# A change to a kernel

A Trainium2 kernel in Tile. Each change is traced through the code before it is run; then its result is given, and at the end why.

## The inputs

From the reference program:

~~~python
D_MODEL = 1024
BATCH = 1
SEQ = 128
DEPTH = 2
DEC_BATCH = 1
DEC_SEQ = 1024
PAST_LEN = 128
GRID_W = 64
POS_BASE = 10000.0
EPS = 1e-6
D_FF = 4 * D_MODEL
MIX_WIDTH = D_MODEL
N_MOD = 6
S5_CH = 3 * MIX_WIDTH // 4
S5_GROUP = 16
S5_GROUPS = S5_CH // S5_GROUP
S5_STATE = 64
DT_MIN = 1e-3
DT_MAX = 1e-1
FNET_CH = MIX_WIDTH - S5_CH
FNET_GROUPS = 4
FNET_GW = FNET_CH // FNET_GROUPS
POOL_WINDOWS = (2, 4, 8, 16)
POOL_GROUPS = len(POOL_WINDOWS)
POOL_CH = MIX_WIDTH // 2
POOL_GW = POOL_CH // POOL_GROUPS
GMLP_CH = MIX_WIDTH - POOL_CH
GMLP_HEADS = 4
GMLP_HD = GMLP_CH // GMLP_HEADS
GMLP_CHUNK = 128
kernel_name = "hybrid_s5_fnet_pool_gmlp_diffusion_step"
F32 = jnp.float32
~~~

The reference program's inputs, by name, type and shape:

~~~text
x_prompt: float32 [1, 128, 1024]
x_sample: float32 [1, 1024, 1024]
state_l0_s5_re: float32 [1, 2, 48, 64]
state_l0_s5_im: float32 [1, 2, 48, 64]
c: float32 [1, 1024]
c_ctx: float32 [1024]
l0_w_mod: float32 [1024, 6144]
l0_b_mod: float32 [6144]
l0_g_mix_pre: float32 [1024]
l0_g_mix_post: float32 [1024]
l0_g_ff_pre: float32 [1024]
l0_g_ff_post: float32 [1024]
l0_w_ff1: float32 [1024, 4096]
l0_w_ff2: float32 [4096, 1024]
l0_w_in: float32 [1024, 1024]
l0_w_out: float32 [1024, 1024]
l0_s5_lambda_re: float32 [2, 48, 64]
l0_s5_lambda_im: float32 [2, 48, 64]
l0_s5_log_dt: float32 [2, 48]
l0_s5_b_re: float32 [2, 48, 64, 16]
l0_s5_b_im: float32 [2, 48, 64, 16]
l0_s5_c_re: float32 [2, 48, 16, 64]
l0_s5_c_im: float32 [2, 48, 16, 64]
l0_s5_d: float32 [768]
l0_s5_w_glu: float32 [768, 768]
l0_s5_b_glu: float32 [768]
l0_fnet_w: float32 [4, 64, 64]
l0_fnet_b: float32 [4, 64]
l1_w_mod: float32 [1024, 6144]
l1_b_mod: float32 [6144]
l1_g_mix_pre: float32 [1024]
l1_g_mix_post: float32 [1024]
l1_g_ff_pre: float32 [1024]
l1_g_ff_post: float32 [1024]
l1_w_ff1: float32 [1024, 4096]
l1_w_ff2: float32 [4096, 1024]
l1_w_in: float32 [1024, 1536]
l1_w_out: float32 [1024, 1024]
l1_pool_w: float32 [4, 128, 128]
l1_pool_scale: float32 [512]
l1_gmlp_ln_g: float32 [512]
l1_gmlp_ln_b: float32 [512]
l1_gmlp_ws: float32 [4, 128, 128]
l1_gmlp_bs: float32 [4, 128]
~~~

## The kernel

This version passes the check below. Parts that the changes do not touch are left out, as marked.

~~~python
import math
from contextlib import ExitStack
import numpy as np
import concourse.bass as bass
import concourse.tile as tile
from concourse import mybir
F32 = mybir.dt.float32
FR = mybir.dt.float32r
I32 = mybir.dt.int32
BF16 = mybir.dt.bfloat16
AF = mybir.ActivationFunctionType
ALU = mybir.AluOpType
PSUM = bass.MemoryType.PSUM
D = 1024
NT = 9
EPS = 1e-6
G = 384
# ... lines 18 to 20 left out
NQ = 48
# ... lines 22 to 27 left out
TB = 3
# ... lines 29 to 33 left out
        self.K, self.names, self.n = K, names, 0
    def tile(self, shape, dtype, name=None, tag=None, bufs=None):
        self.n += 1
        return slot(self.K, self.names[(self.n - 1) % len(self.names)], shape, dtype, name)
def slot(K, n, shape, dtype=F32, name=None):
    return K.slab.tile(shape, dtype, name=name or n, tag=n)
class Acts:
    def __init__(self, K):
        self.K, self.t = K, {}
# ... lines 43 to 48 left out
def stage_tile(K, name="st"):
    return K.wst.tile([128, 8 * YC], F32, name=name, tag="st")
SLAB = [f"A{n}" for n in range(16)] + [f"W{n}" for n in range(8)] + [f"R{n}" for n in range(8)] + ["Y0", "Y1", "T"]
def ap_of(t, off, dims):
    return bass.AP(tensor=t.tensor, offset=t.offset + off, ap=[list(t.ap[0])] + [list(d) for d in dims])
def load_unit(K, src, n=1024, tags=("wh", "wl")):
    nc = K.nc
    st = stage_tile(K)
    nc.sync.dma_start(st[:, :n], src)
    wh = K.whp.tile([128, 1024], FR, name="wh", tag=tags[0])
    wl = K.wlp.tile([128, 1024], FR, name="wl", tag=tags[1])
# ... lines 60 to 62 left out
def mm3(nc, ps, sh, sl, mh, ml, start, stop, shared=False):
    nc.tensor.matmul(ps, sh, mh, start=start, stop=False, skip_group_check=shared)
    nc.tensor.matmul(ps, sh, ml, start=False, stop=False, skip_group_check=shared)
    nc.tensor.matmul(ps, sl, mh, start=False, stop=stop, skip_group_check=shared)
def bank(K, name, tags=None):
    tags = tags or K.bank_tags
    tag, bufs = tags[K.turn % len(tags)]
    K.turn += 1
    return K.psum.tile([128, 512], F32, name=name, tag=tag, bufs=bufs)
def mod_chunk(K, layer, ch):
    nc = K.nc
    ps = K.psum.tile([128, 512], F32, name="pmod", tag=K.mod_tag, bufs=2)
    sts = []
    for h in range(4):
        pool, tag = K.mod_pools[K.mod_turn % len(K.mod_pools)]
        K.mod_turn += 1
        st = stage_tile(K, "mst") if tag == "st" else pool.tile([128, 1024], F32, name="mst", tag=tag)
        nc.sync.dma_start(st[:, :1024], K.A[f"w_mod{layer}"][ch, :, h])
        sts.append((h, st))
        if len(sts) < K.mod_gather:
            continue
        for m, st in sts[::-1]:
            for k in range(2):
                kb = 2 * m + k
                j = kb % 4
                nc.tensor.matmul(ps[32 * j:32 * j + 32, :], K.csil[:, kb, :], st[:, 512 * k:512 * k + 512],
                                 start=kb < 4, stop=kb >= 4, skip_group_check=True)
# ... lines 90 to 93 left out
def mod_cols(K, layer, piece, post, plus, half, out):
    nc = K.nc
    mrow = mod_chunk(K, layer, 2 * piece + half)
# ... lines 97 to 99 left out
    bias = K.vec[layer]["b_mod"][:, 8 * piece + 4 * half:8 * piece + 4 * half + 4]
    nc.vector.tensor_reduce(out, ap_of(pc, 0, [(128, 4), (1, 2), (32, 4)]), axis=mybir.AxisListType.X, op=ALU.add)
    nc.vector.tensor_tensor(out, out, bias[:, :, None].to_broadcast([128, 4, 2]), op=ALU.add)
    if post is not None:
        nc.vector.scalar_tensor_tensor(out, out, plus, post[:, 4 * half:4 * half + 4, None].to_broadcast([128, 4, 2]),
                                       op0=ALU.add, op1=ALU.mult)
def mod_gate(K, layer, piece, post, half, dst):
# ... lines 107 to 109 left out
    mod_cols(K, layer, piece, post, 0.0, half, g)
# ... lines 111 to 113 left out
    nc.sync.dma_start(dst[:, 512 * half:512 * half + 512].rearrange("s (k n) -> k s n", n=128), row[:8, :128])
def mod_jobs(K, wanted):
    jobs = []
    for layer, name, piece, what in wanted:
        if name[0] == "g":
            out = K.tc.dram_tile([2, D], F32, name=f"gate{layer}_{piece}")
        else:
            out = K.const.tile([128, 8, 2], F32, name=f"mc{layer}_{piece}")
        K.mod[layer][name] = out
        post = K.vec[layer][what] if what else None
        for half in range(2):
            if name[0] == "g":
                jobs.append(lambda a=(K, layer, piece, post, half, out): mod_gate(*a))
            else:
                o = out[:, 4 * half:4 * half + 4]
                jobs.append(lambda a=(K, layer, piece, post, 1.0, half, o): mod_cols(*a))
    return jobs
def rms_scales(K, ys):
    nc, v = K.nc, K.nc.vector
    n = len(ys)
# ... lines 134 to 148 stand in the diff
def act_tiles(K, g):
    if K.actp is None:
        return K.made.group(g)
    ts = [K.actp.tile([128, 8, G], FR, name=n, tag=n) for n in ("ah", "al")]
    return [[t[:, kb] for kb in range(8)] for t in ts]
def transpose_group(K, g, xn, scale, shift, diag=None):
    nc = K.nc
    ah, al = act_tiles(K, g)
    for kb in range(8):
        ps = bank(K, "ptr", K.side_tags)
        for i in range(3):
            x = xn[i][:, 128 * kb:128 * kb + 128]
# ... lines 161 to 165 left out
        tmp = K.small.tile([128, G], F32, name="tmp", tag="tmp", bufs=TB)
        for lo, hi, s in group_streams(g):
            nc.scalar.activation(tmp[:, lo:hi], ps[:, lo:hi], AF.Identity, scale=scale[:, kb, s:s + 1],
                                 bias=shift[:, kb, s:s + 1])
        if kb % 8 in AHA:
            nc.scalar.activation(ah[kb], tmp, AF.Copy)
        else:
            nc.vector.tensor_copy(ah[kb], tmp)
        nc.vector.tensor_tensor(al[kb], tmp, ah[kb].bitcast(F32), op=ALU.subtract)
    return ah, al
def mm_cm(K, g, act, w, ps, kbs=range(8)):
    ah, al = act
    wh, wl = w
    for kb in kbs:
        s = slice(128 * kb, 128 * kb + 128)
        mm3(K.nc, ps[:, :G], wh[:, s], wl[:, s], ah[kb], al[kb], kb == 0, kb == 7)
def mm_tm(K, i, act, w, ps):
    ah, al = act
    c = slice(128 * i, 128 * i + 128)
    for kb in range(8):
        wh, wl = w[kb // 2]
        s = slice(512 * (kb % 2), 512 * (kb % 2) + 512)
        K.nc.tensor.matmul(ps, ah[kb][:, c], wh[:, s], start=kb == 0, stop=False)
        K.nc.tensor.matmul(ps, ah[kb][:, c], wl[:, s], start=False, stop=False)
        K.nc.tensor.matmul(ps, al[kb][:, c], wh[:, s], start=False, stop=kb == 7)
def build(tc, A):
    nc = tc.nc
    K = Ctx()
    K.tc, K.nc, K.A = tc, nc, A
    K.actp = None
    K.turn = K.mod_turn = 0
    K.mod_gather = 1
    with ExitStack() as top:
        K.const = top.enter_context(tc.tile_pool(name="const", bufs=1))
        K.small = top.enter_context(tc.tile_pool(name="small", bufs=2))
        vec = K.const.tile([128, A["vec"].shape[1]], F32, name="vec")
        nc.sync.dma_start(vec, A["vec"])
        cst = K.const.tile([128, A["cst"].shape[1]], F32, name="cst")
        nc.sync.dma_start(cst, A["cst"])
        K.ident = cst[:, 0:128]
        K.delta = cst[:, 128:144]
        K.cst = cst
        K.vec = []
        o = 16
        for layer in range(2):
            d = {}
            for name, n in VEC[layer]:
                d[name] = vec[:, o:o + n]
                o += n
            K.vec.append(d)
        csil = K.const.tile([128, 8, 32], F32, name="csil")
# ... lines 217 to 222 stand in the diff
        K.whp = top.enter_context(tc.tile_pool(name="whp", bufs=4, reuse_waits="tile"))
        K.wlp = top.enter_context(tc.tile_pool(name="wlp", bufs=4, reuse_waits="tile"))
        K.mod = [{}, {}]
        gd, yd = layer0_scan(K)
        K.psum = top.enter_context(tc.tile_pool(name="psum", bufs=1, space=PSUM, reuse_waits="tile"))
        K.bank_tags, K.side_tags = [("s0", 1), ("s1", 1), ("s2", 1)], [("t", 2)]
        K.actp = None
        K.slab = top.enter_context(tc.tile_pool(name="slab", bufs=1, reuse_waits="tile"))
        for n in SLAB:
            slot(K, n, [128, 1152], F32, "spare")
        slot(K, "E", [128, D], F32, "spare")
        mix = glu(K, gd, yd)
        for layer in range(2):
            xq = mixer_out(K, layer, mix)
            hd, hp = ff_up(K, layer, xq, K.late if layer == 0 else ())
# ... lines 238 to 240 left out
def layer0_scan(K):
    tc, nc, A = K.tc, K.nc, K.A
    v = nc.vector
    with ExitStack() as ph:
        K.bank_tags, K.side_tags = [("m", 2), ("y", 2)], [("e", 2)]
        modp = ph.enter_context(tc.tile_pool(name="modp", bufs=2))
        K.mod_row = lambda: modp.tile([128, 512], F32, name="mrow", tag="mrow")
        K.mod_tag = "m"
        K.mod_pools = [(K.whp, "wh"), (K.wlp, "wl")]
# ... lines 250 to 254 left out
        with ExitStack() as pa:
            K.psum = pa.enter_context(tc.tile_pool(name="psum_z", bufs=1, space=PSUM, reuse_waits="tile"))
# ... lines 257 to 259 left out
            with tc.tile_pool(name="io", bufs=1, reuse_waits="tile") as io:
                with tc.tile_pool(name="preptmp", bufs=1, side="right") as tmp:
                    s5_params(K, prep, tmp)
                    xsv = A["x_sample"].rearrange("(c s) d -> s c d", s=8)
                    xsd = K.xs.rearrange("(c s) d -> s c d", s=8)
                    def xtile(t):
                        return io.tile([128, D], F32, name=f"x{t}", tag=f"x{t % 6}")
                    for t in range(3, 6):
                        io.tile([128, D], F32, name="spare", tag=f"x{t}")
# ... lines 269 to 274 left out
                    def load(g):
                        for t in range(3 * g, 3 * g + 3):
                            if g:
                                xn.append(xtile(t))
# ... lines 279 to 282 left out
                    posr = tmp.tile([128, 512], F32, name="posr")
                    def normed(g):
                        if g == 0:
                            pp = bank(K, "ppos", [("p", 2)])
                            nc.tensor.matmul(pp, tab[:, 512:640], tab[:, 0:512], start=True, stop=True)
                            nc.scalar.activation(posr, pp, AF.Copy)
                        for t in range(3 * g, 3 * g + 3):
                            if t == 8:
                                continue
                            x = xn[t]
                            pp = bank(K, "ppos", [("p", 2)])
                            nc.tensor.matmul(pp, tab[:, 640 + 128 * t:768 + 128 * t], tab[:, 0:512],
                                             start=True, stop=True)
                            v.tensor_tensor(x[:, 512:], x[:, 512:], pp, op=ALU.add)
                            v.tensor_tensor(x[:, :512], x[:, :512], posr, op=ALU.add)
                        for i, r in enumerate(rms_scales(K, xn[3 * g:3 * g + 3])):
                            K.last_diag = v.tensor_scalar(diag[3 * g + i], K.ident, r, None, op0=ALU.mult)
                    order = ExitStack()
                    order.enter_context(tc.manual_schedule(engines={nc.sync.engine}))
                    load(0)
                    normed(0)
                    jobs = mod_jobs(K, ((0, "sc1", 1, "g_mix_pre"), (0, "sh1", 0, None)))
                    K.mod_pools = [(K.wst, "st")] * 3 + [(io, f"x{t}") for t in range(3, 6)]
                    for half in range(2):
                        jobs[half]()
                        jobs[2 + half]()
                    K.mod_pools = [(K.whp, "wh"), (K.wlp, "wl")]
                    first = [6, 7, 0, 1]
# ... lines 311 to 335 left out
            S = K.S5
# ... lines 337 to 347 left out
            with tc.tile_pool(name="zt", bufs=2, side="right", reuse_waits="tile") as ztp:
# ... lines 349 to 386 left out
        K.psum = ph.enter_context(tc.tile_pool(name="psum_s", bufs=1, space=PSUM, reuse_waits="tile"))
        fn_scope = ph.enter_context(ExitStack())
        fp = fn_scope.enter_context(tc.tile_pool(name="fn", bufs=1, reuse_waits="tile"))
        with tc.tile_pool(name="s5", bufs=1, side="right", reuse_waits="tile") as s5:
# ... lines 391 to 424 left out
def fnet_jobs(K, fp, zbs, yd):
    nc, A = K.nc, K.A
# ... lines 427 to 437 left out
        ps = K.psum.tile([128, 512], F32, name="pab", tag="e", bufs=2)
# ... lines 439 to 442 left out
    def step(par, n):
        i = 2 * n + 1 - par
        if n == 0:
            for b in range(2):
                acc[b] = K.psum.tile([128, 512], F32, name=f"pacc{b}", tag="m", bufs=2)
        tab = K.whp.tile([128, 1024], FR, name="wh", tag="wh")
        st = stage_tile(K)[:, :1024]
        nc.sync.dma_start(st, A["dft_s"][i])
        nc.scalar.activation(tab, st, AF.Copy)
        ps = channels(i)
        ah = fp.tile([128, 512], FR, name="fah", tag="fah", bufs=1)
        al = fp.tile([128, 512], FR, name="fal", tag="fal", bufs=1)
        nc.scalar.activation(ah, ps, AF.Copy)
        v.tensor_tensor(al, ps, ah.bitcast(F32), op=ALU.subtract)
        for cs in range(2):
            cols = slice(256 * cs, 256 * cs + 256)
            th, tl = tab[:, 0:512][:, cols], tab[:, 512:1024][:, cols]
            for b in range(2):
                o = slice(256 * b + 128 * cs, 256 * b + 128 * cs + 128)
                mm3(nc, acc[b][:, cols], ah[:, o], al[:, o], th, tl, n == 0 and cs == 0, n == 3, True)
                if par == 0 and cs == 0:
                    for x in (ah, al):
                        nc.tensor.matmul(acc[b][:, 511:512], x[:, o].bitcast(F32), sign[:, (7 - i) // 2 % 2:(7 - i) // 2 % 2 + 1],
                                         start=False, stop=False, skip_group_check=True)
        if n < 3:
            return
        for b in range(2):
            raw = fp.tile([128, 512], F32, name="fraw", tag="fal", bufs=1)
            nc.scalar.activation(raw, acc[b], AF.Copy)
            if par == 0:
                even[b] = pm = fp.tile([128, 512], F32, name=f"fe{b}")
            else:
                pm = fp.tile([128, 512], F32, name="fo", tag="fah", bufs=1)
            sine = raw[:, 256:511]
            v.tensor_tensor(pm[:, 1:256], raw[:, 1:256], sine, op=ALU.add)
            v.tensor_tensor(pm[:, 257:512], raw[:, 1:256], sine, op=ALU.subtract)
            nc.scalar.activation(ap_of(pm, 0, [(256, 2)]), ap_of(raw, 0, [(511, 2)]), AF.Copy)
            if par == 0:
                continue
            ev = even[b]
            for h, (op, rop) in enumerate(((ALU.add, ALU.subtract), (ALU.subtract, ALU.add))):
                y = fp.tile([128, 512], F32, name="fy", tag="fy", bufs=1)
                v.tensor_tensor(y[:, 0:257], ev[:, 0:257], pm[:, 0:257], op=op)
                v.tensor_tensor(y[:, 511:256:-1], ev[:, 257:512], pm[:, 257:512], op=rop)
                nc.sync.dma_start(yd[b, :, 512 * h:512 * h + 512], y)
    def prompt():
        ps = channels(8)
# ... lines 490 to 507 left out
def glu(K, gd, yd):
    tc, nc, A = K.tc, K.nc, K.A
    v = nc.vector
    made = Acts(K)
    acts = [made.group(g) for g in range(3)]
    if True:
        where = Slots(K, *(f"R{n}" for n in range(8)), "Y0", "Y1", "T", "W7")
        gh, gl = [], []
        for g in range(3):
            for out, name in ((gh, "gh"), (gl, "gl")):
                parts = [where.tile([128, 3, G], FR, name) for _ in range(2)]
                out.append([parts[b // 3][:, b % 3] for b in range(6)])
        misc = slot(K, "E", [128, D], F32, "misc")
        ggs = slot(K, "W6", [128, 2, G], F32, "gg")
        for b in range(6):
            gt = stage_tile(K, "gt")
            nc.sync.dma_start(gt, gd[b])
            for g in range(3):
                for c0, view in nat(gt, g):
                    n = 8 * view.shape[1]
# ... lines 528 to 533 left out
        for b in range(2):
            yb = stage_tile(K, "gt")
            nc.sync.dma_start(yb[:, :1152], yd[b])
            for g in range(3):
                ps = bank(K, "pf", K.side_tags)
                nc.tensor.matmul(ps[:, :G], fw[:, b], yb[:, G * g:G * g + G], start=True, stop=True)
                bias = K.vec[0]["fnet_b"][:, b:b + 1]
                tmp = K.small.tile([128, G], F32, name="tmp", tag="tmp", bufs=TB)
                ah, al = acts[g]
                nc.scalar.activation(ah[6 + b], ps[:, :G], AF.Identity, bias=bias)
                v.tensor_scalar(tmp, ps[:, :G], bias, None, op0=ALU.add)
                v.tensor_tensor(al[6 + b], tmp, ah[6 + b].bitcast(F32), op=ALU.subtract)
        for o in range(6):
            wh, wl = load_unit(K, A["w_glu"][o], 768)
            for g in range(3):
                ps = bank(K, "pg")
                for kb in range(6):
                    s = slice(128 * kb, 128 * kb + 128)
                    mm3(nc, ps[:, :G], wh[:, s], wl[:, s], gh[g][kb], gl[g][kb], kb == 0, kb == 5)
                k = (3 * o + g) % 2
                sig = misc[:, G * k:G * k + G]
                nc.scalar.activation(sig, ps[:, :G], AF.Sigmoid, bias=K.vec[0]["b_glu"][:, o:o + 1])
# ... lines 556 to 558 left out
                ah, al = acts[g]
                nc.scalar.activation(ah[o], gg, AF.Copy)
                v.tensor_tensor(al[o], gg, ah[o].bitcast(F32), op=ALU.subtract)
    return acts
def norm_load(K, layer, which, s, t):
    gate = K.mod[layer]["gt1" if which == 0 else "gt2"]
    K.nc.sync.dma_start(t, gate[s:s + 1, :].to_broadcast([128, D]))
    return t
def add_normed(K, layer, which, gt, tiles, ys):
    nc, A = K.nc, K.A
    v = nc.vector
    last = layer == 1 and which == 1
    rs = [r for y in ys for r in rms_scales(K, [y])] if last else rms_scales(K, ys)
    xts = []
    for t, y in zip(tiles, ys):
        xt = stage_tile(K, "xr")[:, :D]
        xts.append(xt)
        if t == 8:
            nc.sync.dma_start(xt, A["x_prompt"] if layer == 0 and which == 0 else K.xpd)
        else:
            nc.sync.dma_start(xt, K.xs[128 * t:128 * t + 128, :])
        v.tensor_tensor(y, y, gt[int(t == 8)], op=ALU.mult)
    for t, y, xt, r in zip(tiles, ys, xts, rs):
        if last:
            out = A["out_p"] if t == 8 else A["out_s"][128 * t:128 * t + 128, :]
        else:
            out = K.xpd if t == 8 else K.xs[128 * t:128 * t + 128, :]
        v.scalar_tensor_tensor(y, y, r, xt, op0=ALU.mult, op1=ALU.add)
        nc.sync.dma_start(out, y)
    if last:
# ... lines 589 to 650 stand in the diff
    w = [[load_unit(K, A[f"w_out{layer}"][0, n]) for n in range(4)], []]
    whp, wlp = K.whp, K.wlp
    K.whp = K.wlp = Slots(K, *(f"W{n}" for n in range(8)))
    for n in range(4):
# ... lines 655 to 674 stand in the diff
    v = nc.vector
    hd = [tc.dram_tile([4, 128, 7, 512], F32, name=f"hd{layer}_{c}") for c in range(4)]
    hp = [tc.dram_tile([128, 8, 2, 2, 32], F32, name=f"hp{layer}_{c}") for c in range(4)]
    hp2, hs = Slots(K, "W3", "W4", "W5"), Slots(K, "R4", "R6")
    K.mod_row = lambda: hs.tile([128, 512], F32, "mrow")
    K.mod_tag = "t"
    K.mod_pools = [(Slots(K, "E"), "mst"), (K.wst, "st")]
    K.mod_gather = 2
    def pair(p):
        raw = []
        for n in range(2):
            st = stage_tile(K)
            nc.sync.dma_start(st[:, :1024], A[f"w_ff1_{layer}"][2 * p + n])
            raw += [st[:, 0:512], st[:, 512:1024]]
        a11, a12, a21, a22 = raw
        ps = {x: K.psum.tile([128, 2, 512], F32, name=f"pu{x}", tag=f"s{(k + p) % 3}", bufs=1)
              for k, x in enumerate("ABC")}
        ca, cb = slot(K, "W6", [128, 2, 2, 288], F32, "c"), slot(K, "W7", [128, 1152], F32, "c")
        u, u7 = cb[:, 576:1088], stage_tile(K, "u")[:, :512]
        w, half = {}, [None]
        def split(i, x):
            if half[0] is None:
                half[0] = [pl.tile([128, 1024], FR, name=n, tag=n) for pl, n in ((K.whp, "wh"), (K.wlp, "wl"))]
                w[i] = [t[:, :512] for t in half[0]]
            else:
                w[i] = [t[:, 512:] for t in half[0]]
                half[0] = None
            wh, wl = w[i]
            nc.scalar.activation(wh, x, AF.Copy)
            v.tensor_tensor(wl, x, wh.bitcast(F32), op=ALU.subtract)
        def weights(i):
            if i == 1:
                split(1, a11)
            elif i == 2:
                split(2, a12)
            elif i == 6:
                v.tensor_tensor(u, a21, a22, op=ALU.add)
                split(5, u)
                v.tensor_tensor(u, u, a11, op=ALU.add)
                split(6, u)
            elif i == 7:
                v.tensor_tensor(u7, a11, a21, op=ALU.add)
                split(7, u7)
            elif i == 3:
                v.tensor_tensor(u, u, a12, op=ALU.add)
                split(3, u)
            elif i == 4:
                split(4, a22)
        def product(x, i, start, js):
            if i not in w:
                weights(i)
            wh, wl = w[i]
            for j in js:
                h, l = xq[j][i]
                for kb in range(4):
                    s = slice(128 * kb, 128 * kb + 128)
                    mm3(nc, ps[x][:, j, :288], wh[:, s], wl[:, s], h[:, kb], l[:, kb], start and kb == 0, kb == 3, True)
# ... lines 732 to 734 left out
        def store_prompt(n, half, h):
            nc.sync.dma_start(hp[c][:, 2 * q + n, :, half], h[:, :, 256:288])
# ... lines 737 to 739 left out
        for ks in ((11, 22), (12, 21)):
            x = hp2.tile([128, 2, 2, 288], F32, "h")
            hh.update({k: x[:, n] for n, k in enumerate(ks)})
        def run(js):
            g = slice(js[0], js[-1] + 1)
            part = lambda x: ps[x][:, g, :288]
            def copied(x, k):
                nc.scalar.activation(cs[k][:, g], part(x), AF.Copy)
            def hidden(k, x, c):
                h = hh[k][:, g]
                v.tensor_tensor(h, part(x), cs[c][:, g], op=ALU.subtract)
                v.scalar_tensor_tensor(h, h, 0.0, h, op0=ALU.max, op1=ALU.mult)
            product("A", 1, True, js)
# ... lines 753 to 762 stand in the diff
            hidden(12, "C", 2)
            product("A", 4, False, js)
            h = hh[21][:, g]
            nc.scalar.activation(h, part("A"), AF.Relu)
            nc.scalar.activation(h, h, AF.Square)
        for js in ((0,), (1,)) if p == 0 else ((0, 1),):
            run(js)
        h11, h22, h12, h21 = (hh[k] for k in (11, 22, 12, 21))
# ... lines 771 to 781 left out
        rt = [hs.tile([128, 2, 512], F32, "hsum") for _ in range(2)]
# ... lines 783 to 795 left out
    K.mod_gather = 1
# ... lines 797 to 800 left out
def ff_down(K, layer, hd, hp):
    tc, nc, A = K.tc, K.nc, K.A
    v = nc.vector
    zq = {(a, b, n): slot(K, f"W{4 * a + 2 * b + n}", [128, 2, 512], F32, "z") for a in range(2) for b in range(2)
          for n in range(2)}
    zr = [slot(K, f"R{n}", [128, 2, 512], F32, "zr") for n in range(6)]
    zpr = slot(K, "R6", [128, 2, 512], F32, "zpr")
# ... lines 808 to 813 left out
    hraw = Slots(K, "A6", "A7", "A8")
    pp = Slots(K, "A9", "A10")
    up, up7 = Slots(K, "Y0", "Y1"), Slots(K, "T")
    w2p = Slots(K, *(f"A{n}" for n in range(11, 16)))
    loads = [0]
    def weight_tile():
        loads[0] += 1
        if loads[0] % 8 < 3:
            return stage_tile(K, "raw")[:, :1024].rearrange("p (q n) -> p q n", q=2)
        return w2p.tile([128, 2, 512], F32, "raw")
    turn = 0
    for c in range(4):
        nq = (2, 2 if c < 3 else 1)
        nb = 2 * sum(nq)
        hpt = stage_tile(K, "hpt")[:, :1024].rearrange("p (b n) -> p b n", b=8)
        nc.sync.dma_start(hpt[:, :nb], hp[c][:, :nb].rearrange("p b j h n -> p b (j h n)"))
        hph = pp.tile([128, 8, 128], FR, name="hph", tag="hph")
        hpl = pp.tile([128, 8, 128], FR, name="hpl", tag="hpl")
        nc.scalar.activation(hph[:, :nb], hpt[:, :nb], AF.Copy)
        v.tensor_tensor(hpl[:, :nb], hpt[:, :nb], hph[:, :nb].bitcast(F32), op=ALU.subtract)
        ppr = [K.psum.tile([128, 512], F32, name="ppr", tag="t", bufs=2) for _ in range(2)]
        us = [up.tile([128, 2, 512], F32, "u") for _ in range(2)]
# ... lines 836 to 843 left out
        for i in (5, 0, 6, 1, 7, 4, 3, 2):
            ps = []
            if i:
                for a in range(2):
                    ps.append(K.psum.tile([128, 2, 512], F32, name="pz", tag=f"s{turn % 3}", bufs=1))
                    turn += 1
            for s in range(2):
# ... lines 851 to 859 left out
                plain = {1: (0, 0), 2: (0, 1), 0: (1, 0), 4: (1, 1)}.get(i)
                w = quad(s, *plain) if plain else u
                wh = K.whp.tile([128, 1024], FR, name="wh", tag="wh").rearrange("p (q n) -> p q n", q=2)[:, :n]
                wl = K.wlp.tile([128, 1024], FR, name="wl", tag="wl").rearrange("p (q n) -> p q n", q=2)[:, :n]
                nc.scalar.activation(wh, w, AF.Copy)
                v.tensor_tensor(wl, w, wh.bitcast(F32), op=ALU.subtract)
                if plain:
                    o, k = plain
                    for q in range(n):
                        b = 4 * s + 2 * q + k
                        first = i in (1, 0) and s == 0 and q == 0
                        end = i in (2, 4) and s == 1 and q == n - 1
                        nc.tensor.matmul(ppr[o], hph[:, b], wh[:, q], start=first, stop=False, skip_group_check=True)
# ... lines 873 to 878 left out
                hh = hq.tile([128, 2, 512], FR, name="hh", tag="hh", bufs=3)[:, :n]
                hl = hq.tile([128, 2, 512], FR, name="hl", tag="hl", bufs=3)[:, :n]
                if i == 1:
                    nc.scalar.activation(hh, x, AF.Copy, scale=-1.0)
                    v.scalar_tensor_tensor(hl, x, -1.0, hh.bitcast(F32), op0=ALU.mult, op1=ALU.subtract)
                else:
                    nc.scalar.activation(hh, x, AF.Copy)
                    v.tensor_tensor(hl, x, hh.bitcast(F32), op=ALU.subtract)
                for tp in range(4):
                    t = slice(128 * tp, 128 * tp + 128)
                    o = ps[tp // 2][:, tp % 2]
                    for q in range(n):
                        nc.tensor.matmul(o, hh[:, q, t], wh[:, q], start=s == 0 and q == 0, stop=False)
                        nc.tensor.matmul(o, hh[:, q, t], wl[:, q], start=False, stop=False)
                        nc.tensor.matmul(o, hl[:, q, t], wh[:, q], start=False, stop=s == 1 and q == n - 1)
            for a in range(2 if i else 0):
                for b in range(2):
# ... lines 896 to 900 left out
                    if c == 3:
                        for to, x, y, op in ZC.get(i, ()):
# ... lines 903 to 910 left out
    fh = [slot(K, n, [128, 2, 512], FR, "fh") for n in ("R7", "Y0")]
    fl = [slot(K, n, [128, 2, 512], FR, "fl") for n in ("E", "Y1")]
    g2 = slot(K, "T", [128, 2, 2, 128], FR, "g2")
    gh, gl = g2[:, 0], g2[:, 1]
    for a, src in ((0, hd[3][3, :, 0:2, :]), (1, hd[3][3, :, 2:5:2, :])):
        x = stage_tile(K, "hr")[:, :1024].rearrange("p (q n) -> p q n", q=2)
        nc.sync.dma_start(x, src)
        nc.scalar.activation(fh[a], x, AF.Copy)
        v.tensor_tensor(fl[a], x, fh[a].bitcast(F32), op=ALU.subtract)
    x = stage_tile(K, "hr")[:, :256].rearrange("p (q n) -> p q n", q=2)
    nc.sync.dma_start(x, hp[3][:, 6:8].rearrange("p b j h n -> p b (j h n)"))
    nc.scalar.activation(gh, x, AF.Copy)
    v.tensor_tensor(gl, x, gh.bitcast(F32), op=ALU.subtract)
    gt = [norm_load(K, layer, 1, s, slot(K, f"R{s}", [128, D], F32, "gt")) for s in range(2)]
    y = {8: zpr}
    acts = []
# ... lines 927 to 933 stand in the diff
                wh, wl = w2[n]
                if t == 8:
                    h, l = gh[:, n], gl[:, n]
                else:
                    k = (0, 3)[half] if n == 0 else (1, 2)[half]
                    s = slice(256 * a + 128 * b, 256 * a + 128 * b + 128)
                    h, l = fh[k // 2][:, k % 2, s], fl[k // 2][:, k % 2, s]
                    y[t] = zq[a, b, half]
                for o in range(2):
                    m = slice(512 * o, 512 * o + 512)
# ... lines 944 to 947 left out
        ts = sorted(tiles)
        ys = [y[t].rearrange("p o n -> p (o n)") for t in ts]
        add_normed(K, layer, 1, gt, ts, ys)
        if layer == 0:
            acts.append(transpose_group(K, ts[0] // 3, ys, K.mod[1]["sc1"], K.mod[1]["sh1"]))
    return acts
def layer1_mixer(K, acts):
    tc, nc, A = K.tc, K.nc, K.A
# ... lines 956 to 962 stand in the diff
    if True:
        misc = slot(K, "E", [128, D], F32, "misc")
        misc2 = slot(K, "T", [128, 2, 144], F32, "misc2")
        pw = misc[:, 0:512].rearrange("p (b n) -> p b n", b=4)
        nc.sync.dma_start(pw, A["pool_w"])
        inv = misc[:, 512:576].rearrange("p (b n) -> p b n", b=4)
        nc.sync.dma_start(inv, A["pool_inv"])
        w = [load_unit(K, A["w_in1"][4 + b]) for b in range(4)]
# ... lines 971 to 975 left out
        for b in range(4):
            w = load_unit(K, A["w_in1"][b])
            zt = [zs.tile([128, 1040], F32, "zp"), misc[:, 608 + 144 * (b % 2):752 + 144 * (b % 2)]]
            for x, n in zip(zt, (1024, 128)):
# ... lines 980 to 989 left out
            for s, n in enumerate((1024, 128)):
# ... lines 991 to 1002 left out
                for k, x in enumerate((0, n - h)):
                    v.tensor_tensor(ends[:, k, :h], s0[:, x:x + h], inv[:, b, 8 * k:8 * k + h], op=ALU.mult)
                    v.tensor_tensor(u0[:, x:x + h], ends[:, k, :h], u0[:, x:x + h], op=ALU.subtract)
            for g in range(3):
# ... lines 1007 to 1009 left out
                    nc.tensor.matmul(ps[:, lo:hi], pw[:, b], zt[s][:, o:o + hi - lo], start=lo == 0, stop=True,
                                     skip_group_check=True)
                nc.scalar.activation(mx[g][b], ps[:, :G], AF.Copy, scale=V["pool_scale"][:, b:b + 1])
    if True:
        m0, m1 = (slot(K, n, [128, 1152], F32, "misc") for n in ("R7", "R6"))
        bc = [m0[:, 0:512], m0[:, 512:1024], m1[:, 0:512]]
        for k in range(3):
            nc.sync.dma_start(bc[k], A["gm_rows"][:, k].to_broadcast([128, 512]))
# ... lines 1018 to 1029 stand in the diff
                vt = vt2[i // 2][:, i % 2]
                nc.scalar.activation(vt.rearrange("p h d -> p (h d)"), ps, AF.Gelu_apprx_tanh)
                st = mm[:, 1096:1120].rearrange("p (h x) -> p h x", x=6)
                for h in range(4):
                    v.bn_stats(st[:, h], vt[:, h])
                    v.bn_aggr(mv[:, 4 * i + h], st[:, h])
                vts.append(vt)
            rs = mm[:, 1048:1096].rearrange("p (k x) -> p k x", x=12)
            v.tensor_scalar(rs[:, 0], mv[:, :, 1], EPS, None, op0=ALU.add)
            nc.scalar.activation(rs[:, 1], rs[:, 0], AF.Sqrt)
            v.reciprocal(rs[:, 1], rs[:, 1])
            v.tensor_tensor(rs[:, 2], rs[:, 1], rs[:, 1], op=ALU.mult)
            v.tensor_tensor(rs[:, 2], rs[:, 2], rs[:, 0], op=ALU.mult)
            v.tensor_scalar(rs[:, 2], rs[:, 2], -0.5, 1.5, op0=ALU.mult, op1=ALU.add)
            v.tensor_tensor(rs[:, 3], rs[:, 1], rs[:, 2], op=ALU.mult)
            return vts, mv, rs
        svt = Slots(K, "T")
        def gated(g, vts, mv, rs):
            tmps = svt.tile([128, 2, 4, 128], F32, "svt")
            for i in range(3):
                vt = vts[i]
                c = slice(128 * i, 128 * i + 128)
                for h in range(4):
                    k = 4 * i + h
                    v.tensor_scalar(vt[:, h], vt[:, h], mv[:, k, 0:1], rs[:, 3, k:k + 1], op0=ALU.subtract, op1=ALU.mult)
                v2 = vt.rearrange("p h d -> p (h d)")
# ... lines 1056 to 1058 left out
                for h in range(4):
                    nc.tensor.matmul(sv[:, 128 * h:128 * h + 128], vt[:, h], ws[:, h], start=h == 0, stop=True,
                                     skip_group_check=True)
                tmp = tmps[:, i % 2]
                v.tensor_tensor(tmp.rearrange("p h q -> p (h q)"), sv, bc[2], op=ALU.add)
                for k in range(2):
                    o = mp[g][2 + k][:, :, c]
                    v.tensor_tensor(o, o, tmp[:, 2 * k:2 * k + 2], op=ALU.mult)
            ah, al = made.group(g)
# ... lines 1068 to 1077 stand in the diff
def exp_parts(K, pool, x, n):
    nc = K.nc
    T = lambda name, dt=F32: pool.tile([128, n], dt, name=name, tag=name)
    v = nc.vector
    xc, k, r, q, p, e = T("ex_xc"), T("ex_k"), T("ex_r"), T("ex_q"), T("ex_p"), T("ex_e", I32)
    v.tensor_scalar(xc, x, -87.0, 88.0, op0=ALU.max, op1=ALU.min)
    v.tensor_scalar(k, xc, 1.4426950408889634, MAGIC, op0=ALU.mult, op1=ALU.add)
    v.tensor_scalar(k, k, MAGIC, None, op0=ALU.subtract)
# ... lines 1086 to 1096 left out
def s5_params(K, prep, tmp):
    nc, A = K.nc, K.A
    S = K.S5 = Ctx()
    S.col = prep.tile([128, 5, NQ], F32, name="s5col")
    nc.sync.dma_start(S.col, A["s5_col"])
    S.ntab = tmp.tile([128, 2, 34], F32, name="ntab")
    nc.sync.dma_start(S.ntab, A["s5_n"])
def s5_inputs(K, prep, tmp):
    nc, A, S = K.nc, K.A, K.S5
    S.b_in = tmp.tile([128, 2, NQ, 16], F32, name="s5b")
# ... lines 1107 to 1110 left out
    K.last_load = nc.sync.dma_start(S.d, A["s5_d"])
def s5_prep(K, prep, tmp):
# ... lines 1113 to 1121 left out
    T = lambda name, n=NQ: tmp.tile([128, n], F32, name=name, tag=name)
    lr, li, ldt = col[:, 0], col[:, 1], col[:, 2]
    dt, x, th, em, mag = T("dt"), T("x"), T("th"), T("em"), T("mag")
    pw, p = exp_parts(K, tmp, ldt, NQ)
# ... lines 1126 to 1128 left out
    pw, p = exp_parts(K, tmp, x, NQ)
# ... lines 1130 to 1132 left out
    inv = 1.0 / (2.0 * math.pi)
    ch = float(np.float32(round(inv * 2 ** 14) / 2 ** 14))
    cm = float(np.float32(inv - ch))
    t1, hi, lo, f, ff, g = T("t1"), T("hi"), T("lo"), T("f"), T("ff"), T("g")
# ... lines 1137 to 1149 left out
    for dst, n0, n, q in ((fe, 0, 10, 0), (fe, 0, 10, 24), (rr, 10, 24, 0), (rr, 10, 24, 24)):
        ta = tmp.tile([128, 24, n], F32, name="ta", tag="ta")
        tb = tmp.tile([128, 24, n], F32, name="tb", tag="tb")
# ... lines 1153 to 1158 left out
        tr = tmp.tile([128, 24, n], F32, name="tr", tag="tr")
# ... lines 1160 to 1211 left out
def s5_tables(K, pool, hb, ef):
# ... lines 1213 to 1216 left out
    def T(shape, name, bufs=1):
        return pool.tile(shape, F32, name=name, tag=name, bufs=bufs)
# ... lines 1219 to 1234 left out
        ps = K.psum.tile([128, 512], F32, name="pet", tag="e", bufs=2)
# ... lines 1236 to 1271 left out
def s5_inputs_of(K, pool, hb, zd):
# ... lines 1273 to 1277 left out
    def T(shape, name, bufs):
        return pool.tile(shape, F32, name=name, tag=name, bufs=bufs)
# ... lines 1280 to 1300 left out
    for q in range(4):
        nc.scalar.activation(rho[:, q], K.cst[:, 144 + SC * (q // 2):144 + SC * (q // 2 + 1)], AF.Copy,
                             scale=S.rho[:, q0 + q:q0 + q + 1])
# ... lines 1304 to 1312 left out
def s5_scan(K, pool, hb, W, fin):
# ... lines 1314 to 1317 left out
    def T(shape, name, bufs=1):
        return pool.tile(shape, F32, name=name, tag=name, bufs=bufs)
# ... lines 1320 to 1358 left out
    py = [K.psum.tile([128, 512], F32, name=f"py{par}", tag="y", bufs=2) for par in range(2)]
# ... lines 1360 to 1382 left out
def cols(a):
# ... lines 1384 to 1502 left out
    for name, shape in _OUTS.items():
# ... lines 1504 to 1508 left out
    st = got["out_state"].reshape(2, 64, 2, HB, 2, 2).transpose(2, 4, 3, 5, 0, 1).reshape(2, 1, 2, 48, 64)
    return (got["out_p"].reshape(1, 128, 1024), got["out_s"].reshape(1, 1024, 1024),
            np.ascontiguousarray(st[0]), np.ascontiguousarray(st[1]))
~~~

## The check

Each version is built for the chip and then run in the instruction-level simulator with its race detector on. The run must end, and the outputs must be finite and agree with the reference within bounds. A version can fail by a data race, a semaphore race, a deadlock, NaN or inf, wrong values, a read of memory that it has not written, or a refusal by the build. The simulator fills memory that was never written with NaN and refuses most reads of bytes that still belong to an earlier tile. Tile gives a tile its slot at its first write; tiles of one tag take their slots in the order in which the code first writes them, while other ready work may be reordered; a deadlock over slots is found when the kernel is built.

## Change 1, to the kernel above

~~~diff
--- before.py
+++ after.py
@@ -134,15 +134,17 @@
     t = K.small.tile([128, 6, 3], F32, name="rms", tag="rms", bufs=4)
     for i, y in enumerate(ys):
         junk = K.small.tile([128, D], BF16, name="junk", tag="junk", bufs=1)
-        nc.scalar.activation(junk, y, AF.Square, accum_out=t[:, 0, i:i + 1])
+        nc.scalar.activation(junk, y, AF.Square, scale=0.5 / math.sqrt(D), accum_out=t[:, 0, i:i + 1])
     t = t[:, :, :n]
-    v.tensor_scalar(t[:, 1], t[:, 0], 1.0 / D, EPS, op0=ALU.mult, op1=ALU.add)
-    nc.scalar.activation(t[:, 2], t[:, 1], AF.Sqrt)
+    nc.scalar.activation(t[:, 2], t[:, 0], AF.Sqrt, bias=K.eps)
+    v.tensor_scalar(t[:, 1], t[:, 0], EPS / 4, None, op0=ALU.add)
     v.reciprocal(t[:, 3], t[:, 2])
-    v.tensor_tensor(t[:, 4], t[:, 3], t[:, 3], op=ALU.mult)
-    v.tensor_tensor(t[:, 4], t[:, 4], t[:, 1], op=ALU.mult)
-    v.tensor_scalar(t[:, 4], t[:, 4], -0.5, 1.5, op0=ALU.mult, op1=ALU.add)
-    v.tensor_tensor(t[:, 5], t[:, 3], t[:, 4], op=ALU.mult)
+    if n == 1:
+        v.scalar_tensor_tensor(t[:, 4], t[:, 1], t[:, 3], t[:, 2], op0=ALU.mult, op1=ALU.add)
+    else:
+        v.tensor_tensor(t[:, 4], t[:, 1], t[:, 3], op=ALU.mult)
+        v.tensor_tensor(t[:, 4], t[:, 4], t[:, 2], op=ALU.add)
+    v.reciprocal(t[:, 5], t[:, 4])
     return [t[:, 5, i:i + 1] for i in range(n)]
 def group_streams(g):
     return [(0, 384, 0)] if g < 2 else [(0, 256, 0), (256, 384, 1)]
@@ -217,6 +219,8 @@
         nc.gpsimd.memset(csil, 0.0)
         nc.scalar.activation(csil[:, :, 0:2], vec[:, 0:16].rearrange("p (k s) -> p k s", s=2), AF.Silu)
         K.csil = csil
+        K.eps = K.const.tile([128, 1], F32, name="eps")
+        nc.gpsimd.memset(K.eps, EPS / 4)
         K.xs = tc.dram_tile([D, D], F32, name="xs")
         K.xpd = tc.dram_tile([128, D], F32, name="xpd")
         K.wst = top.enter_context(tc.tile_pool(name="wst", bufs=4, reuse_waits="tile"))
@@ -589,62 +593,81 @@
         return
     for y, r in zip(ys, rms_scales(K, ys)):
         v.tensor_scalar(y, y, r, None, op0=ALU.mult)
+PLACE = {t: (n // 4, n % 4 // 2, n % 2) for n, t in enumerate((0, 1, 2, 6, 7, 3, 4, 5))}
 XQ = {}
-for _ks, _ns in (([(j, i, p) for i in (1, 2) for j in (0, 1) for p in "hl"], [f"A{n}" for n in range(8)]),
-                 ([(0, 6, "h"), (0, 6, "l"), (1, 6, "h"), (0, 5, "h"), (0, 5, "l"), (0, 7, "h"), (0, 7, "l"), (0, 3, "h")],
-                  [f"A{n}" for n in range(8, 16)]),
-                 ([(0, 3, "l"), (0, 4, "h"), (0, 4, "l")], ["W0", "W1", "W2"]),
-                 ([(1, 6, "l"), (1, 5, "h"), (1, 5, "l")], ["Y0", "Y1", "T"]),
-                 ([(1, 7, "h"), (1, 7, "l"), (1, 3, "h"), (1, 3, "l")], ["R0", "R1", "R2", "R3"]),
-                 ([(1, 4, "h"), (1, 4, "l")], ["R5", "R7"])):
-    XQ.update(zip(_ks, _ns))
-def raw_tile(K, t, y, raw, scale, shift):
+for _j, _ns in ((0, "A0 A1 A2 A3 A4 A11 A12 A13 A14 A15 R1 R0 R3 W0"),
+                (1, "A5 A6 A7 A8 A9 A10 W1 W2 Y0 Y1 T R2 R5 R7")):
+    XQ.update(zip([(_j, i, p) for i in (1, 2, 5, 6, 7, 3, 4) for p in "hl"], _ns.split()))
+def raw_tile(K, t, y, raw, scale, shift, both=False):
     nc = K.nc
     v = nc.vector
+    tmp = stage_tile(K, "praw")[:, :1024].rearrange("p (k n) -> p k n", k=8) if t == 8 else None
     for kh in range(2):
         ps = bank(K, "ptr", K.side_tags)
         for k in range(4):
             nc.tensor.transpose(ps[:, 128 * k:128 * k + 128], y[:, 512 * kh + 128 * k:512 * kh + 128 * k + 128], K.ident)
         for k in range(4):
             kb = 4 * kh + k
+            x = ps[:, 128 * k:128 * k + 128]
             if t == 8:
-                for j in range(2):
-                    for b in range(2):
-                        nc.scalar.activation(raw[j][2 * kh + b][:, k, 256:288],
-                                             ps[:, 128 * k + 64 * j + 32 * b:128 * k + 64 * j + 32 * b + 32],
-                                             AF.Identity, scale=scale[:, kb, 1:2], bias=shift[:, kb, 1:2])
+                nc.scalar.activation(tmp[:, kb], x, AF.Identity, scale=scale[:, kb, 1:2], bias=shift[:, kb, 1:2])
                 continue
-            o = raw[t // 4][2 * kh + t % 4 // 2][:, k, 128 * (t % 2):128 * (t % 2) + 128]
-            x = ps[:, 128 * k:128 * k + 128]
-            if k % 2:
+            j, half, b = PLACE[t]
+            o = raw[j][2 * kh + half][:, k, 128 * b:128 * b + 128]
+            if both and k % 2:
                 v.tensor_scalar(o, x, scale[:, kb, 0:1], shift[:, kb, 0:1], op0=ALU.mult, op1=ALU.add)
             else:
                 nc.scalar.activation(o, x, AF.Identity, scale=scale[:, kb, 0:1], bias=shift[:, kb, 0:1])
-def factors(K, j, raw, xq):
+        if t == 8:
+            for j in range(2):
+                for half in range(2):
+                    o = 64 * j + 32 * half
+                    nc.gpsimd.tensor_copy(raw[j][2 * kh + half][:, :, 256:288], tmp[:, 4 * kh:4 * kh + 4, o:o + 32])
+def factor_steps(K, j, raw, xq, parts):
     nc = K.nc
     v = nc.vector
     b11, b12, b21, b22 = raw
-    def split(i, x):
-        h, l = xq[j][i] = [slot(K, XQ[j, i, p], [128, 4, 288], FR, f"x{j}{i}{p}") for p in "hl"]
+    def part(i, p, cols):
+        if (i, p) not in made:
+            made[i, p] = slot(K, XQ[j, i, p], [128, 4, 288], FR, f"x{j}{i}{p}")
+            if p == "l":
+                xq[j][i] = [made[i, "h"], made[i, "l"]]
+        return made[i, p][:, :, cols]
+    made = {}
+    def first(i, x, cols):
+        nc.scalar.activation(part(i, "h", cols), x[:, :, cols], AF.Copy, scale=-1.0 if i == 1 else 1.0)
+    def rest(i, x, cols):
+        h, l = (part(i, p, cols) for p in "hl")
         if i == 1:
-            nc.scalar.activation(h, x, AF.Copy, scale=-1.0)
-            v.scalar_tensor_tensor(l, x, -1.0, h.bitcast(F32), op0=ALU.mult, op1=ALU.subtract)
+            v.scalar_tensor_tensor(l, x[:, :, cols], -1.0, h.bitcast(F32), op0=ALU.mult, op1=ALU.subtract)
         else:
-            nc.scalar.activation(h, x, AF.Copy)
-            v.tensor_tensor(l, x, h.bitcast(F32), op=ALU.subtract)
-    split(1, b11)
-    split(2, b21)
-    v.tensor_tensor(b11, b11, b12, op=ALU.subtract)
-    split(5, b11)
-    v.tensor_tensor(b11, b11, b22, op=ALU.add)
-    split(6, b11)
-    v.tensor_tensor(b12, b12, b22, op=ALU.subtract)
-    split(7, b12)
-    split(3, b22)
-    v.tensor_tensor(b21, b21, b11, op=ALU.subtract)
-    split(4, b21)
+            v.tensor_tensor(l, x[:, :, cols], h.bitcast(F32), op=ALU.subtract)
+    def summed(x, y, op, cols):
+        v.tensor_tensor(x[:, :, cols], x[:, :, cols], y[:, :, cols], op=op)
+    whole = slice(0, 288)
+    steps = []
+    def step(*fs):
+        steps.append(lambda: [f[0](*f[1:]) for f in fs])
+    step((first, 1, b11, whole), (first, 2, b21, whole), (rest, 1, b11, whole))
+    if len(parts) > 1:
+        step((rest, 2, b21, whole))
+    for cols in parts:
+        step((summed, b11, b12, ALU.subtract, cols), (first, 5, b11, cols))
+        step((summed, b12, b22, ALU.subtract, cols), (first, 7, b12, cols))
+        step((rest, 5, b11, cols))
+        step((summed, b11, b22, ALU.add, cols), (first, 6, b11, cols))
+        step((rest, 7, b12, cols), (first, 3, b22, cols))
+        step((rest, 6, b11, cols))
+        step((summed, b21, b11, ALU.subtract, cols))
+        step((rest, 3, b22, cols))
+    if len(parts) == 1:
+        steps.insert(3, lambda: rest(2, b21, whole))
+    step((first, 4, b21, whole))
+    step((rest, 4, b21, whole))
+    return steps
 def mixer_out(K, layer, acts):
-    nc, A = K.nc, K.A
+    tc, nc, A = K.tc, K.nc, K.A
+    v = nc.vector
     raw = [[slot(K, f"R{4 * j + n}", [128, 4, 288], F32, "raw") for n in range(4)] for j in range(2)]
     yp = Slots(K, "Y0", "Y1", "E")
     m = K.mod[layer]
@@ -655,20 +678,86 @@
         w[1].append(load_unit(K, A[f"w_out{layer}"][1, n]))
     K.whp, K.wlp = whp, wlp
     gt = norm_load(K, layer, 0, 0, slot(K, "T", [128, D], F32, "gt"))
-    y = {}
-    for t, h in [(t, h) for h in range(2) for t in range(3)] + [(t, h) for t in (3, 8, 4, 5, 6, 7) for h in range(2)]:
+    y, sums = {}, {}
+    todo = []
+    def fill(n):
+        for _ in range(min(n, len(todo))):
+            todo.pop(0)()
+    def inverse(x, t, k):
+        v.reciprocal(t[:, k + 1], t[:, k])
+        v.scalar_tensor_tensor(t[:, k + 2], x, t[:, k + 1], t[:, k], op0=ALU.mult, op1=ALU.add)
+        v.reciprocal(t[:, k + 2], t[:, k + 2])
+        return t[:, k + 2]
+    def squares(x, out):
+        n = x.shape[1]
+        junk = K.small.tile([128, D], BF16, name="junk", tag="junk", bufs=1)
+        nc.scalar.activation(junk[:, :n], x, AF.Square, scale=0.5 / math.sqrt(D), accum_out=out)
+    def half_out(t, h):
         if h == 0:
             y[t] = yp.tile([128, D], F32, "y")
+            sums[t] = K.small.tile([128, 12, 1], F32, name="rms", tag="rms2", bufs=4)
+        g = gt
+        if t == 8:
+            if h == 0:
+                sums["g"] = norm_load(K, layer, 0, 1, stage_tile(K, "gt")[:, :D])
+            g = sums["g"]
+        s = sums[t]
+        c = slice(512 * h, 512 * h + 512)
         ps = bank(K, "po")
         mm_tm(K, t % 3, acts[t // 3], w[h], ps)
-        nc.scalar.activation(y[t][:, 512 * h:512 * h + 512], ps, AF.Copy)
-        if h == 1:
-            g = norm_load(K, layer, 0, 1, stage_tile(K, "gt")[:, :D]) if t == 8 else gt
-            add_normed(K, layer, 0, {int(t == 8): g}, [t], [y[t]])
-            raw_tile(K, t, y[t], raw, m["sc2"], m["sh2"])
+        squares(ps, s[:, h])
+        if h == 0:
+            nc.scalar.activation(s[:, 2], s[:, 0], AF.Identity, bias=K.eps)
+        v.tensor_tensor(y[t][:, c], ps, g[:, c], op=ALU.mult)
+    def normed(t, between=(1, 1, 0)):
+        s = sums[t]
+        xt = stage_tile(K, "xr")[:, :D]
+        if t == 8:
+            nc.sync.dma_start(xt, A["x_prompt"] if layer == 0 else K.xpd)
+        else:
+            nc.sync.dma_start(xt, K.xs[128 * t:128 * t + 128, :])
+        nc.scalar.activation(s[:, 4], s[:, 1], AF.Sqrt, bias=s[:, 2])
+        fill(between[0])
+        v.tensor_tensor(s[:, 3], s[:, 1], s[:, 2], op=ALU.add)
+        r = inverse(s[:, 3], s, 4)
+        v.scalar_tensor_tensor(y[t], y[t], r, xt, op0=ALU.mult, op1=ALU.add)
+        nc.sync.dma_start(K.xpd if t == 8 else K.xs[128 * t:128 * t + 128, :], y[t])
+        squares(y[t], s[:, 7])
+        nc.scalar.activation(s[:, 9], s[:, 7], AF.Sqrt, bias=K.eps)
+        fill(between[1])
+        v.tensor_scalar(s[:, 8], s[:, 7], EPS / 4, None, op0=ALU.add)
+        r = inverse(s[:, 8], s, 9)
+        v.tensor_scalar(y[t], y[t], r, None, op0=ALU.mult)
+        raw_tile(K, t, y[t], raw, m["sc2"], m["sh2"], t == 5)
+        fill(between[2])
     xq = [{}, {}]
-    for j in range(2):
-        factors(K, j, raw[j], xq)
+    with tc.manual_schedule(engines={v.engine}):
+        for h in range(2):
+            for t in range(3):
+                half_out(t, h)
+                if h:
+                    normed(t)
+        for t in (8, 6):
+            for h in range(2):
+                half_out(t, h)
+            normed(t)
+        todo += factor_steps(K, 0, raw[0], xq, [slice(0, 288)])
+        for h in range(2):
+            half_out(7, h)
+        normed(7, (1, 1, 1))
+        for t in (3, 4, 5):
+            half_out(t, 0)
+            fill(2 if t < 5 else 3)
+        last = todo.pop()
+        fill(99)
+        for t in (3, 4):
+            half_out(t, 1)
+            normed(t)
+        todo += factor_steps(K, 1, raw[1], xq, [slice(0, 128), slice(128, 288)])
+        half_out(5, 1)
+        todo.insert(2, last)
+        normed(5, (1, 2, 9))
+        fill(99)
     return xq
 def ff_up(K, layer, xq, jobs):
     tc, nc, A = K.tc, K.nc, K.A
@@ -753,10 +842,13 @@
             copied("A", 1)
             product("B", 2, True, js)
             hidden(11, "B", 1)
-            product("A", 6, False, js)
-            copied("A", 2)
-            product("C", 5, True, js)
-            copied("C", 5)
+            for i in (5, 6) if js == (1,) else (6, 5):
+                if i == 6:
+                    product("A", 6, False, js)
+                    copied("A", 2)
+                else:
+                    product("C", 5, True, js)
+                    copied("C", 5)
             product("A", 7, False, js)
             hidden(22, "A", 5)
             product("C", 3, False, js)
@@ -927,7 +1019,7 @@
     K.made = Acts(K)
     for tiles in ((2, 0, 1), (3, 4, 5), (8, 6, 7)) if layer == 0 else ((2,), (3,), (6,), (7,), (8,), (0,), (1,), (4,), (5,)):
         for t in tiles:
-            a, half, b = t // 4, t % 4 // 2, t % 2
+            a, half, b = PLACE.get(t, (0, 0, 0))
             po = K.psum.tile([128, 2, 512], F32, name="pz", tag=f"s{turn % 3}", bufs=1)
             turn += 1
             for n in range(2):
@@ -956,7 +1048,7 @@
     v = nc.vector
     V = K.vec[1]
     mp = [[slot(K, n, [128, 2, G], F32, "mx") for n in ns] for ns in
-          (("W0", "W1", "Y0", "Y1"), ("W2", "W3", "R2", "R3"), ("W4", "W5", "R4", "R5"))]
+          (("W0", "W1", "Y0", "Y1"), ("W4", "W5", "R4", "R5"), ("W2", "W3", "R2", "R3"))]
     mx = [[ts[kb // 2][:, kb % 2] for kb in range(8)] for ts in mp]
     made = Acts(K)
     zs, ws2 = Slots(K, "W6", "W7"), Slots(K, "R0", "R1")
@@ -1018,12 +1110,12 @@
         ws = m1[:, 512:1024].rearrange("p (h q) -> p h q", h=4)
         nc.sync.dma_start(ws, A["gm_ws"])
         w = [load_unit(K, A["w_in1v"][n]) for n in range(4)]
-        out = []
+        out = [None] * 3
         def values(g):
             vts = []
-            mm = (m0, m1)[g % 2]
+            mm = (m0, m1)[g // 2]
             mv = mm[:, 1024:1048].rearrange("p (k x) -> p k x", x=2)
-            vt2 = [slot(K, n, [128, 2, 4, 128], F32, "vt") for n in (("W6", "R0"), ("W7", "R1"))[g % 2]]
+            vt2 = [slot(K, n, [128, 2, 4, 128], F32, "vt") for n in (("W6", "R0"), ("W7", "R1"))[g // 2]]
             for i in range(3):
                 ps = bank(K, "pvv")
                 mm_tm(K, i, acts[g], w, ps)
@@ -1068,10 +1160,10 @@
             for kb in range(8):
                 nc.scalar.activation(ah[kb], mx[g][kb], AF.Copy)
                 v.tensor_tensor(al[kb], mx[g][kb], ah[kb].bitcast(F32), op=ALU.subtract)
-            out.append((ah, al))
+            out[g] = ah, al
         held = values(0)
-        for g in range(3):
-            nxt = values(g + 1) if g < 2 else None
+        for g in (0, 2, 1):
+            nxt = values({0: 2, 2: 1}[g]) if g != 1 else None
             gated(g, *held)
             held = nxt
     return out
~~~

### Trace

1. Hunks in order.
   - `rms_scales`: scaled squares, `Sqrt` with `bias=K.eps`, one Heron step in rows 0..5 of the "rms" tile.
   - `build`: `K.eps`, [128,1], GpSimd memset.
   - `PLACE`, `XQ`, `raw_tile`, `factor_steps`: new token placement, new slot names, the prompt goes through stage tile "praw" and GpSimd.
   - `mixer_out`: new tile order, tag "rms2" (4 bufs), VectorE in manual order.
   - `ff_up`: products 5 and 6 swapped for `js == (1,)`.
   - `ff_down`: `PLACE.get`.
   - `layer1_mixer`: `mp` names of groups 1 and 2 exchanged, `out[g]`, `g // 2`, group order 0, 2, 1.

2. Arithmetic of `rms_scales`. With `scale=0.5 / math.sqrt(D)` the accumulator gives mean/4. Row 2 is s = sqrt(mean/4 + EPS/4), row 1 is the same sum without the root, row 3 is 1/s. Row 4 is row1/s + s, about 2s = sqrt(mean + EPS), and row 5 is its reciprocal. For n = 1 the scalar `t[:, 3]` is [128,1]; for n = 3 two tensor ops do the same. The values agree with the old form.

3. Who writes `K.eps`? `nc.gpsimd.memset(K.eps, EPS / 4)` in SBUF, traced before `layer0_scan`, the first caller. ScalarE computes func(scale*in + bias) with a per-partition bias, as the Trainium skill's ScalarE page states. Closed.

4. Columns of `sums[t]`, [128,12,1]. Halves write columns 0 and 1; column 2 is s0 + EPS/4; column 4 = sqrt(s1 + s2); column 3 = s1 + s2; `inverse(…, s, 4)` writes 5 and 6. The second norm writes 7, 8, 9 and `inverse(…, s, 9)` writes 10 and 11. The highest index is 11 of 12, and each column is written before its read. The squares come from `ps` before the gate multiply, as the old rms did. ScalarE and VectorE both read the `ps` bank; Tile serializes two engines on one bank, so the PSUM collision named by the Trainium skill's PSUM page is kept off.

5. Rings. "rms2" order: 0,1,2,8 | 6,7,3,4 | 5. Tile 5 takes the slot of 6, whose last read is in `normed(6)`, earlier. `yp`: 0→Y0, 1→Y1, 2→E, 8→Y0, 6→Y1, 7→E, 3→Y0, 4→Y1, 5→E; each predecessor is normed first. Stage tiles: tile 8 holds at most "gt", "xr" and "praw" against 4 buffers.

6. `PLACE`: 0,1,2,6 go to j = 0 and 7,3,4,5 to j = 1; 5 is (1,1,1). `raw[0]` is complete after tiles 0,1,2,8,6, and `factor_steps(K, 0, …)` joins `todo` after `normed(6)`. For j = 1, `normed(5, (1, 2, 9))` runs three steps before `raw_tile(5)`: the first step, `rest` 2 and `last`. These touch b11 and b21, which are half 0; tile 5 writes only b12 and b22. Their prompt columns 256:288 came with tile 8. No step reads an unwritten column.

7. Prompt copy: `tmp[:, 4 * kh:4 * kh + 4, o:o + 32]` with o = 64j + 32half is [128,4,32], matching the destination and the old PSUM offsets. GpSimd sees only SBUF here. Legal.

8. Does a slot of `XQ` get rewritten before its old tile is finished, in VectorE's fixed order? For j = 0, after the insert: f1,f2,r1; b11−b12,f5; b12−b22,f7; r2; r5; b11+b22,f6; r7,f3; r6; b21−b11; r3; f4; r4.
   - f3 takes R1 (b12) after r7, its last reader.
   - r3 takes R0 (b11) after the b21 subtraction.
   - f4 takes R3 (b22) after r3.
   - r4 takes W0, which holds a weight of `w[1]`; it is popped as `last` and runs after `half_out(5, 1)`.
   The arithmetic matches the old sequence, r2 preceding the change of b21.

9. j = 1, two column parts. `last` stands at index 2 and ends the use of R2, taken later by r3 of j = 1. f7/r7 take Y0/Y1 after tiles 3 and 4; f6/r6 take W1/W2 and f3 takes T after `half_out(5, 1)`. f4/r4 take R5/R7 after the second part's r7 and r3. R4, R6, W3..W7 and E remain for `ff_up`. Every write follows its predecessor's last use in code order, so the manual order adds no cycle here.

10. A slots. The body of `Acts.group` is left out; 48 pieces of 384 in 16 tiles of 1152 fit a packing of A0..A5, A5..A10, A10..A15. Under it, j = 0 (A0..A4, A11..A15) uses no slot of group 1, and j = 1 (A5..A10) starts after `half_out(5, 1)`. Consistent.

11. `ff_up`: `weights(5)` has no branch. Would product 5 first raise a missing key? The order (5, 6) holds only for `js == (1,)`, after `run((0,))` has called `weights(6)`, which splits both. Closed. `hidden(22, "A", 5)` and product 7 follow both in either order.

12. `ff_down` uses the same triple for hidden columns and `zq`, so rows return to token t; t = 8 ignores it.

13. `layer1_mixer` buffers: `g // 2` gives 0 for groups 0 and 1, 1 for group 2. Order: values 0, values 2, gated 0, values 1, gated 2, gated 1. Values 1 reuses m0, W6 and R0 after gated 0 has read them. `out[g]` keeps the index.

14. Under the packing of step 10, gated 0 writes a new A5 tile while old A5 still holds pieces that values 1 reads later in code. Is that a slot cycle? The A5 write waits for the matmuls of values 1. Those need only the banks, freed by the activations of values 2; the activations that follow them need W6/R0, freed by the tensor ops and `sv` matmuls of gated 0, which come before its A copies and need no A slot. No manual order covers this section, so values 1 is ready work that may pass the waiting copy. No cycle appears in the printed lines; the hidden packing leaves some risk.

15. Space: about 4 × 48 bytes plus one [128,1] tile; small.

16. Weighing: values, operands, columns and slot handovers close. The riskiest access is gated 0's write into the shared A slot; it is closed because the matmuls of values 1 need only the banks, freed by the activations of values 2, so they can run. The forecast is a pass, with a slot deadlock as the main alternative.

Verdict before the run: it passes the check (chance of passing: 79 in 100).

### Result

The version passed the check. It also gave the right result on a Trainium2 chip.

## Why change 1 passed

A near version deadlocked:

~~~text
DeadlockException: Deadlock detected!
Tile raw_9721 (needed by I-9722, InstDMACopy from kernel.py::940) is waiting for a slot of tag 'A11' of pool 'slab' (bufs=1); all of that tag's slots are held by x05l_5228.
Tile raw_9723 (needed by I-9724, InstDMACopy from kernel.py::940) is waiting for a slot of tag 'A12' of pool 'slab' (bufs=1); all of that tag's slots are held by x06h_5287.
Tile raw_9786 (needed by I-9787, InstDMACopy from kernel.py::940) is waiting for a slot of tag 'A13' of pool 'slab' (bufs=1); all of that tag's slots are held by x06l_5288.
[cut]
~~~

From that version to this one (the hunks that bear on the fault; 2 others are left out):

~~~diff
--- before.py
+++ after.py
@@ -647,29 +649,20 @@
     def step(*fs):
         steps.append(lambda: [f[0](*f[1:]) for f in fs])
-    def plain(cols):
-        return (first, 1, b11, cols), (rest, 1, b11, cols), (first, 2, b21, cols)
-    if len(parts) == 1:
-        step((first, 1, b11, whole), (first, 2, b21, whole), (rest, 1, b11, whole))
-        step((summed, b11, b12, ALU.subtract, whole), (first, 5, b11, whole))
-        step((rest, 2, b21, whole))
-    else:
-        step((first, 1, b11, whole), (first, 2, b21, whole), (rest, 1, b11, whole))
+    step((first, 1, b11, whole), (first, 2, b21, whole), (rest, 1, b11, whole))
+    if len(parts) > 1:
         step((rest, 2, b21, whole))
     for cols in parts:
-        if len(parts) > 1:
-            step((summed, b11, b12, ALU.subtract, cols), (first, 5, b11, cols))
-            step((summed, b12, b22, ALU.subtract, cols), (first, 7, b12, cols))
+        step((summed, b11, b12, ALU.subtract, cols), (first, 5, b11, cols))
+        step((summed, b12, b22, ALU.subtract, cols), (first, 7, b12, cols))
         step((rest, 5, b11, cols))
         step((summed, b11, b22, ALU.add, cols), (first, 6, b11, cols))
-        if len(parts) == 1:
-            step((summed, b12, b22, ALU.subtract, cols), (first, 7, b12, cols))
-        else:
-            step((rest, 7, b12, cols))
-        step((rest, 6, b11, cols), (first, 3, b22, cols))
+        step((rest, 7, b12, cols), (first, 3, b22, cols))
+        step((rest, 6, b11, cols))
         step((summed, b21, b11, ALU.subtract, cols))
-        if len(parts) == 1:
-            step((rest, 7, b12, cols))
-        step((rest, 3, b22, cols), (first, 4, b21, cols))
-        step((rest, 4, b21, cols))
+        step((rest, 3, b22, cols))
+    if len(parts) == 1:
+        steps.insert(3, lambda: rest(2, b21, whole))
+    step((first, 4, b21, whole))
+    step((rest, 4, b21, whole))
     return steps
 def mixer_out(K, layer, acts):
~~~

The easiest place to break is the two-part factor list for j = 1, because VectorE runs in code order there (`tc.manual_schedule(engines={v.engine})`). Factor 4 is stored over live raw tiles: `XQ` puts its "h" in R5 (`b12`) and its "l" in R7 (`b22`). This version appends `step((first, 4, b21, whole))` and `step((rest, 4, b21, whole))` after the loop over `parts`. By then the second part's reads of `b12` and `b22` precede both writes.

The near version kept `(first, 4, b21, cols)` and `(rest, 4, b21, cols)` inside the loop. In its first part (columns 0 to 128), `first` 4 needs R5, which is held until the second part has read `b12`. `rest` 4 needs that result, and R7 as well. On VectorE it stands ahead of the second part's `summed, b12, b22`. That closes a cycle.

The printed part of the message does not name R5 or R7. It shows later "raw" tiles waiting for A11, A12 and A13, held by x05l, x06h and x06l. Likely these are downstream: `ff_up` reads those factors again in later pairs and cannot finish without j = 1's factor 4. The deciding rule comes from the code: a slot passes on only after its old tile's last reader, which a fixed engine order must place earlier.

The trace in hindsight. The forecast was right. Step 9 decided it: "f4/r4 take R5/R7 after the second part's r7 and r3" is exactly the order that the near version lacked. Recounted: the j = 0 list has 12 steps, of which 3 run in `normed(7, (1, 1, 1))` and 7 in the fills of tiles 3, 4 and 5; `last` is then `rest` 4, as step 8 says. Steps 10 and 14 rested on a guess at the packing in `Acts.group`, whose lines are left out. The pass settles step 14's doubt about a slot cycle in `layer1_mixer`.

To carry over. When work under a fixed engine order is cut into column parts and a result takes over the slot of one of its raw inputs, check that every part's last read of that input comes before the first part's write of the result.
